# A change to a kernel

A Trainium2 kernel in raw Bass. Each change is traced through the code before it is run; then its result is given, and at the end why.

## The inputs

From the reference program:

~~~python
D_MODEL = 1024
BATCH = 1
SEQ = 256
DEPTH = 1
HEAD_DIM = 64
SWA_HEADS = 8
SWA_KV_HEADS = 2
SWA_WINDOW = 128
SWA_BLOCK = 128
RNN_WIDTH = D_MODEL
RNN_BLOCKS = 16
RNN_BLOCK_WIDTH = RNN_WIDTH // RNN_BLOCKS
RNN_CONV = 4
RGLRU_C = 8.0
MOBA_HEADS = 8
MOBA_BLOCK = 256
MOBA_TOPK = 3
NUM_BUCKETS = 32
MAX_DISTANCE = 2048
D_FF = 2816
FFN_CONV = 3
RMS_EPS = 1e-6
NEG_INF = -1e30
N_BRANCH = 3
SWA_Q = SWA_HEADS * HEAD_DIM
SWA_KV = SWA_KV_HEADS * HEAD_DIM
MOBA_W = MOBA_HEADS * HEAD_DIM
IN_WIDTHS = (SWA_Q, SWA_KV, SWA_KV, RNN_WIDTH, RNN_WIDTH, MOBA_W, MOBA_W, MOBA_W, N_BRANCH * D_MODEL)
IN_OFFSETS = tuple(sum(IN_WIDTHS[:i + 1]) for i in range(len(IN_WIDTHS) - 1))
D_IN = sum(IN_WIDTHS)
D_MIX = SWA_Q + RNN_WIDTH + MOBA_W
DEPTH_2 = 2
CHUNK = 64
MEM_LEN = 256
HEAD_GROUP = 64
A_WIDTH = 384
B_WIDTH = 320
C_WIDTH = 320
MIX_WIDTH = A_WIDTH + B_WIDTH + C_WIDTH
N_MIX_GROUPS = MIX_WIDTH // HEAD_GROUP
C_GROUPS = C_WIDTH // HEAD_GROUP
A_KERNEL = 31
X_HEADS = 4
def setup_inputs(seed=0):
    out = dict(first_inputs(seed))
    for name, value in second_inputs(seed + 1).items():
        if name != "x":
            out[name + "_2"] = value
    return out
def setup_inputs(seed=0):
    import zlib
    import numpy as np
    out = dict(_drawn_inputs(seed))
    spreads = {}
    factors = {'norm_mix': 2.819,
     'qnorm_a': 4.773,
     'knorm_a': 8.0,
     'sinks': 5.302,
     'rnn_conv_b': 4.051,
     'rnn_gate_a_b': 8.0,
     'rnn_gate_x_b': 8.0,
     'qnorm_c': 6.119,
     'knorm_c': 8.0,
     'ffn_conv_b': 4.348,
     'ln_a_g_2': 3.002,
     'ln_a_b_2': 3.082,
     'ln_c_g_2': 3.085,
     'ln_c_b_2': 4.079,
     'norm_x_g_2': 7.356,
     'norm_mem_g_2': 4.947,
     'norm_final_g_2': 8.449,
     'norm_ffn_g_2': 3.677}
    for name, (base, spread) in spreads.items():
        noise = np.random.default_rng([zlib.crc32(name.encode()), seed]).standard_normal(out[name].shape)
        drawn = base * np.exp(spread * noise) if base else spread * noise
        out[name] = __import__('jax').numpy.asarray(drawn.astype(out[name].dtype))
    for name, factor in factors.items():
        out[name] = (out[name] * factor).astype(out[name].dtype)
    return out
~~~

## The kernel

This version passes the check below. Parts that the changes do not touch are left out, as marked.

~~~python
from contextlib import ExitStack
import numpy as np
import concourse.bass as bass
from concourse import mybir
ALU = mybir.AluOpType
ACT = mybir.ActivationFunctionType
F32 = mybir.dt.float32
F32R = mybir.dt.float32r
U32 = mybir.dt.uint32
I32 = mybir.dt.int32
AX_X = mybir.AxisListType.X
P = 128
T = 256
TB = T // P
D = 1024
DC = D // P
# ... lines 17 to 23 left out
NE = 8
# ... lines 25 to 28 left out
RAW = 6
# ... lines 30 to 67 left out
def plan(w):
# ... lines 69 to 103 left out
    for j in range(4):
        for b in range(3):
            dense("g", w_in, [(GL + b * D + j * 256, 256)], "act")
# ... lines 107 to 115 left out
    for l in range(2):
# ... lines 117 to 128 left out
        for j in range(4):
            dense(f"xv{l}", w["w_xkv_2"][l], [(D + j * 256, 256)], "dve")
# ... lines 131 to 143 left out
def build_program(nc, w, onehot, out, bias_dram):
# ... lines 145 to 166 left out
                plain_no[n] = len(plain_no)
            else:
                split_no[n] = len(split_no)
            total[n % RAW] += 16 * len(parts)
            landed_at[n] = total[n % RAW]
            size_of[n] = 256 * max(p[1] + p[2] for p in parts)
            n += 1
    n_split = len(split_no)
    mod_slots = [first_slot[g] for m in ("mod1", "mod2", "mod3") for g in stage_groups[m]]
    ctx = ExitStack()
    with ctx:
        def sb(name, shape, dt=F32):
            return ctx.enter_context(nc.sbuf_tensor(name, shape, dt))
        sems = {}
        def sem(name):
            if name not in sems:
                sems[name] = ctx.enter_context(nc.semaphore(name))
            return sems[name]
        raw = sb("raw", [P, RAW, SLOT])
        whi = sb("whi", [P, SPLIT, SLOT], F32R)
        wlo = sb("wlo", [P, SPLIT, SLOT], F32R)
        xT = sb("xT", [P, DC, T])
        hh = sb("hh", [P, DC, T], F32R)
        hl = sb("hl", [P, DC, T], F32R)
        oph = sb("oph", [P, 24, T], F32R)
        opl = sb("opl", [P, 24, T], F32R)
        work = sb("work", [P, DC, T])
        arena = sb("arena", [P, 5888])
        vec = sb("vec", [P, N_VEC])
        mod = sb("mod", [P, 48])
        gain = sb("gain", [P, DC])
        coef = sb("coef", [P, DC])
        tiny = sb("tiny", [P, 8, DC])
        cact = sb("cact", [P, DC])
        rt = sb("rt", [P, T])
        ident = sb("ident", [P, P])
        ones = sb("ones", [P, P])
        hsel = sb("hsel", [P, 162])
        spread = sb("spread", [P, 512])
        sinks = sb("sinks", [P, 8])
        consts = sb("consts", [P, 4])
        small = sb("small", [P, 2, 8])
        pair = ctx.enter_context(nc.psum_tensor("pair", [P, PAIRS, 2, 512], F32))
        misc = ctx.enter_context(nc.psum_tensor("misc", [P, 4, 512], F32))
        banks = pair[:, :, :, :].rearrange("p a b c -> p (a b) c")
        flag = sb("flag", [1, 1], I32)
        rw = sb("rw", [P, DC, NE])
        logit = sb("logit", [P, TB, NE])
        best = sb("best", [P, TB, 8])
        besti = sb("besti", [P, TB, 8], U32)
        topw = sb("topw", [P, TB, 4])
# ... lines 218 to 223 stand in the diff
            v = arena[:, at:at + size]
            if len(shape) == 1:
                return v
            names = "abc"[:len(shape)]
            return v.rearrange(f"p ({' '.join(names)}) -> p {' '.join(names)}",
                               **{k: s for k, s in zip(names, shape)})
        stage_rows = aview(0, NV, P)
        start_sq = aview(3072, DC, T)
        oh = arena[0:32, 2048:2048 + T]
        relb = arena[0:32, 2400:2400 + NHEAD]
        brow = arena[0:NHEAD, 2560:2560 + 512]
        x_tok = work[:, :, :].rearrange("p a b -> p (a b)").rearrange("p (i d) -> p i d", i=TB)
        qa, ka, qc, kc = aview(0, 4, T), aview(1024, 2, T), aview(1536, 4, T), aview(2560, 4, T)
        va, vc = aview(3584, TB, 128), aview(3840, TB, 512)
        qk = aview(0, 14, T)
        qk_sq = aview(4864, 2, 2, T)
        s_buf = [work[:, 0:2, :].rearrange("p a b -> p (a b)")[:, 0:384],
                 work[:, 2:4, :].rearrange("p a b -> p (a b)")[:, 0:384]]
        pt_buf = [work[:, 4:6, :].rearrange("p a b -> p (a b)")[:, 0:384],
                  aview(4864, 384)]
        bias_buf = [work[:, 6, :].rearrange("p (a b) -> p a b", a=2), work[:, 7, :].rearrange("p (a b) -> p a b", a=2)]
# ... lines 245 to 247 left out
        xrp, yg = aview(0, DC, T + 3), aview(2080, DC, T)
        gw = aview(4128, 2, DC, HD)
        xc = aview(5152, 2, T)
        wmul = [aview(4128, 4, T), banks[:, 0:2, :].rearrange("p a (c t) -> p (a c) t", t=T)]
        tmp2 = aview(5152, 2, T)
        g_sig = aview(0, 2, 6, T)
        mrg = aview(3072, 2, 2, T)
        mrg2 = aview(4096, 2, 2, T)
        acc = aview(0, 3, 2, T)
        sg = aview(1536, 3, T)
        uf = aview(2304, 3, T)
        y8 = aview(0, DC, T)
        yap = aview(2048, 3, T + 30)
        cg = aview(2048 + 858, 3, T)
        prod = aview(2048 + 858 + 768, 3, T + 2)
        vb = aview(2048 + 858 + 768 + 774, 3, T)
        sgm = aview(5216, 2, T)
        vcb = cg
        wflat = work[:, :, :].rearrange("p a b -> p (a b)")
        vtok = wflat[:, 0:768].rearrange("p (i f) -> p i f", i=TB)
        wst = wflat[:, 768:768 + 640].rearrange("p (g j) -> p g j", g=5)
        wsl = wflat[:, 1408:1408 + 640].rearrange("p (g j) -> p g j", g=5)
        gb = aview(5216, 3, P)
        sq3 = cg
        m_tok = work[:, :, :].rearrange("p a b -> p (a b)").rearrange("p (i d) -> p i d", i=TB)
        m_sq = oph[:, 0:8, :].rearrange("p a b -> p (a b)").rearrange("p (i d) -> p i d", i=TB)
        queries, keys_at = [b[:, 0:8, :] for b in (oph, opl)], [b[:, 8:16, :] for b in (oph, opl)]
        values_at = [b[:, 16:24, :].rearrange("p a b -> p (a b)").rearrange("p (i d) -> p i d", i=TB) for b in (oph, opl)]
# ... lines 276 to 287 stand in the diff
        tri = rt[:, 0:P]
        def x_bank(l, h):
            return pair[:, 1 - pair_seq[stage_groups[f"xo{l}"][0]] % PAIRS, h % 2, :]
        def exps(h):
            return 3 * (h + 1) if h < 8 else 24 + 2 * (h - 7)
        def gate_last(j):
            return 1 if j == 0 else 6 * j - 1
        @block.sync
        def _(sp):
            def vector_loads():
                sp.wait_ge(sem("rows_cleared"), 1)
                for name, rows in VEC:
                    r = VROW[name]
                    if name in DOUBLED:
                        for half in (0, 64):
                            sp.dma_start(stage_rows[r % P:r % P + 1, r // P, half:half + 64], w[name])\
                                .then_inc(sem("vec_landed"), 16)
                        continue
                    if name in PIECEWISE:
                        per = rows // 3
                        src = w[name] if len(w[name].shape) == 2 else w[name].rearrange("l k c -> (l k) c")
# ... lines 309 to 316 left out
                    dims = "abc"[:len(flat.shape) - 1]
                    if len(flat.shape) == 1:
                        flat = flat.rearrange("(r p) -> r p", p=P)
                    elif len(flat.shape) == 2:
# ... lines 321 to 332 left out
                sp.dma_start(sinks[:], bass.AP(w["sinks"].tensor, 0, [[0, P], [1, 8]])).then_inc(sem("table_landed"), 16)
# ... lines 334 to 337 left out
            for _, slots, _ in groups:
                for parts, _ in slots:
# ... lines 340 to 345 left out
                    dst = raw[:, n % RAW, :].rearrange("p (c m) -> p c m", m=256)
                    for src, c0, nc_, col, width, at_ in parts:
                        sp.dma_start(dst[:, c0:c0 + nc_, at_:at_ + width],
# ... lines 349 to 352 left out
            def source(e, k):
# ... lines 354 to 359 left out
                return wd[e, row:row + 256, :].rearrange("(c p) m -> p c m", p=P), D
            def load(E, e, k):
                r = (n_dense + k) % RAW
                sp.wait_ge(sem("lo_ready"), E * MOE_SLOTS + (n_split + k - RAW + 1))
# ... lines 364 to 384 left out
        def _(pool):
# ... lines 386 to 390 left out
            link(pool.memset(ident[:], 0.0))
            link(pool.affine_select(out=ident[:], in_=ident[:], compare_op=ALU.not_equal, fill=1.0, base=0,
                                    pattern=[[-1, P]], channel_multiplier=1))
            link(pool.memset(ones[:], 1.0))
# ... lines 395 to 413 left out
            for h in range(NHEAD):
                if h >= 2:
                    pool.wait_ge(sem("att_scores"), h - 1)
                pool.dma_start(bias_buf[h % 2], bass.AP(bias_dram.tensor, h * 512, [[1, P], [P, 2], [1, P]]))\
# ... lines 418 to 424 left out
            for l in range(2):
# ... lines 426 to 436 left out
                for k in range(3):
                    for half in range(2):
# ... lines 439 to 441 left out
                        pool.dma_start(gb[64 * half:64 * half + 64, k, :],
                                       bass.AP(w["gmlp_b_2"].tensor, (l * 5 + g) * P, [[0, 64], [1, P]]))\
# ... lines 444 to 452 left out
            pool.iota(iota, pattern=[[1, P]], base=0, channel_multiplier=0,
                      allow_small_or_imprecise_dtypes=True).then_inc(sem("moe_consts"), 1)
        @block.scalar
        def _(act):
            st = {"hi": 0}
            def ahead(n):
                while st["hi"] <= min(n, n_dense - 1):
# ... lines 460 to 468 left out
                    act.copy(whi[:, i % SPLIT, 0:size], raw[:, s % RAW, 0:size]).then_inc(sem("hi_ready"), 1)
# ... lines 470 to 474 left out
            def norm(name, src, after, shift=None):
# ... lines 476 to 482 left out
                act.activation(rt[:], misc[:, 0, 0:T], ACT.Sqrt, bias=consts[:, 0:1], scale=1.0 / D)\
# ... lines 484 to 486 left out
            def high(name, shift=None):
                k = NORM[name]
                for c in range(DC):
                    act.wait_ge(sem("h_scaled"), DC * k + c + 1)
                    if shift is None:
                        act.copy(hh[:, c], work[:, c]).then_inc(sem("h_hi"), 1)
# ... lines 493 to 495 left out
            def mod_row(j):
                act.wait_ge(sem("plain_used"), j + 1)
                act.copy(mrow(j), banks[0:1, 2 + j % 2, 0:T]).then_inc(sem("mod_row"), 1)
            act.wait_ge(sem("c_landed"), 16)
            act.activation(cact[:], cact[:], ACT.Silu).then_inc(sem("c_ready"), 1)
            for j in range(8):
                mod_row(j)
                if j < 4:
                    act.wait_ge(sem("x_turned"), j + 1)
                    act.copy(xT[:, 2 * j:2 * j + 2, :], banks[:, j % 2, :].rearrange("p (c t) -> p c t", c=2))\
# ... lines 506 to 508 left out
                if j == 5:
                    act.wait_ge(sem("squares_summed"), 1)
                    act.activation(rt[:], misc[:, 0, 0:T], ACT.Sqrt, bias=consts[:, 0:1], scale=1.0 / D)\
# ... lines 512 to 519 left out
            act.activation(tiny[:, 1], tiny[:, 0], ACT.Exp, scale=-1.0).then_inc(sem("act_start"), 1)
# ... lines 521 to 523 left out
            for stage, dst in tiles:
                for j, g in enumerate(stage_groups[stage]):
# ... lines 526 to 529 left out
                    act.copy(dst[:, 2 * j:2 * j + 2, :], ps).then_inc(sem("act_read"), 1)
                    i += 1
            for j, g in enumerate(stage_groups["va"]):
                ps = group(g)
                act.copy(va, ps[:, :, 0:P]).then_inc(sem("act_read"), 1)
            act.wait_ge(sem("qk_ss"), 7)
            act.activation(rt[:], misc[:, 0, 0:T], ACT.Sqrt, bias=consts[:, 0:1], scale=1.0 / HD)\
                .then_inc(sem("root_ready"), 1)
            for j, g in enumerate(stage_groups["vc"]):
                ps = group(g)
                act.copy(vc[:, :, j * 256:(j + 1) * 256], ps).then_inc(sem("act_read"), 1)
# ... lines 541 to 551 left out
            def turned(h):
# ... lines 553 to 555 left out
                act.copy(pt_buf[h % 2], misc[:, 2, 0:384]).then_inc(sem("att_pt_sb"), 1)
            def out_high(i):
                act.wait_ge(sem("att_o"), 2 * i + 2)
                chunk = i if i < 4 else 8 + i
                act.copy(oph[:, chunk], banks[:, i % 2, 0:T]).then_inc(sem("att_out_hi"), 1)
# ... lines 561 to 573 left out
            for j, g in enumerate(stage_groups["xr"]):
                ps = group(g)
                act.copy(xrp[:, 2 * j:2 * j + 2, 3:3 + T], ps).then_inc(sem("act_read"), 1)
# ... lines 577 to 592 left out
            for u in range(DC):
                act.activation(wmul[u // 4][:, u % 4], xrp[:, u, 3:3 + T], ACT.Tanh, scale=coef[:, u:u + 1]).then_inc(sem("rnn_tanh"), 1)
            mod_row(16)
            for u in range(DC):
                act.wait_ge(sem("rnn_tanh"), u + 1)
                act.activation(xrp[:, u, 3:3 + T], xrp[:, u, 3:3 + T], ACT.Exp, scale=coef[:, u:u + 1])\
                    .then_inc(sem("rnn_a"), 1)
            for half in range(2):
                mod_row(17 + half)
                act.wait_ge(sem("rnn_w"), 4 * (half + 1))
                act.activation(wmul[half], wmul[half], ACT.Sqrt, scale=-1.0, bias=consts[:, 1:2]).then_inc(sem("rnn_mult"), 1)
            for half in range(2):
                mod_row(19 + half)
                act.wait_ge(sem("rnn_ob"), half + 1)
                act.copy(oph[:, 4 + 4 * half:8 + 4 * half, :], work[:, 4 * half:4 * half + 4, :]).then_inc(sem("rnn_ob_hi"), 1)
# ... lines 608 to 614 left out
            for j in range(4):
# ... lines 616 to 623 left out
                act.copy(oph[:, 16 + 2 * j:18 + 2 * j, :], mrg[:, j % 2]).then_inc(sem("merged_hi"), 1)
# ... lines 625 to 627 left out
            for j in range(FC + 2):
                if j < FC:
# ... lines 630 to 632 left out
                    for m in range(2):
                        act.activation(acc[:, j % 3, m], ps[:, m], ACT.Identity,
                                       scale=vec[:, fw + 88 + 22 * m + j:fw + 89 + 22 * m + j],
# ... lines 636 to 639 left out
                if j >= 2:
                    act.wait_ge(sem("u_ready"), j - 1)
                    act.copy(oph[:, j - 2], uf[:, (j - 2) % 3]).then_inc(sem("u_hi"), 1)
            for l in range(2):
# ... lines 644 to 653 left out
                act.activation(tiny[:, 1, 0:2], tiny[:, 0, 0:2], ACT.Sqrt, bias=consts[:, 0:1], scale=1.0 / D)\
                    .then_inc(sem("mem_rt"), 1)
                ps = group(stage_groups[f"mix_bg{l}"][0])
                act.copy(y8[:, 3:5, :], ps).then_inc(sem("act_read"), 1)
                ps = group(stage_groups[f"mix_bgcg{l}"][0])
                act.copy(y8[0:64, 5, :], ps[0:64, 0]).then_inc(sem("mix_bg2"), 1)
                act.copy(cg[:, 2, :], ps[:, 1]).then_inc(sem("act_read"), 1)
                ps = group(stage_groups[f"mix_cg{l}"][0])
                act.copy(cg[:, 0:2, :], ps).then_inc(sem("act_read"), 1)
                mg = VROW["norm_mem_g_2"] + DC * l
                for c in range(DC):
                    act.wait_ge(sem("mem_turned"), 4 * l + c // 2 + 1)
                    act.activation(oph[:, c], misc[:, c // 2, (c % 2) * T:(c % 2 + 1) * T], ACT.Copy,
                                   scale=vec[:, mg + c:mg + c + 1]).then_inc(sem("mem_hi"), 1)
# ... lines 668 to 675 left out
                def keys(j):
                    ps = group(stage_groups[f"xk{l}"][j])
                    act.copy(keys_at[0][:, 2 * j:2 * j + 2, :], ps).then_inc(sem("kvq_hi"), 1)
                def values(j):
                    ps = group(stage_groups[f"xv{l}"][j])
                    act.copy(values_at[0][:, :, j * 256:(j + 1) * 256], ps).then_inc(sem("kvq_hi"), 1)
# ... lines 682 to 685 left out
                act.activation(rt[:], misc[:, 1, 0:T], ACT.Sqrt, bias=consts[:, 0:1], scale=1.0 / 320).then_inc(sem("root_ready"), 1)
                keys(1)
                for i in range(TB):
                    act.wait_ge(sem("v_turned"), 2 * l + i + 1)
                    act.copy(vtok[:, i, :], misc[:, 2 + i, 0:384]).then_inc(sem("spatial_ready"), 1)
                keys(2)
                act.wait_ge(sem("ws_turned"), l + 1)
                act.copy(wst[:, 0:4, :], misc[:, 0, :].rearrange("p (g j) -> p g j", g=4)).then_inc(sem("spatial_ready"), 1)
                act.copy(wst[:, 4, :], misc[:, 1, 0:P]).then_inc(sem("spatial_ready"), 1)
# ... lines 695 to 699 left out
                act.activation(rt[:], misc[:, 1, 0:T], ACT.Sqrt, bias=consts[:, 0:1], scale=1.0 / 384).then_inc(sem("root_ready"), 1)
# ... lines 701 to 710 left out
                act.activation(rt[:], misc[:, 0, 0:T], ACT.Sqrt, bias=consts[:, 0:1], scale=1.0 / 64)\
                    .then_inc(sem("root_ready"), 1)
                values(2)
                for c in range(DC):
                    act.wait_ge(sem("y_scaled"), DC * l + c + 1)
                    act.copy(hh[:, c], work[:, c]).then_inc(sem("y_hi"), 1)
                values(3)
                norm(f"x{l}", xT, f"mixout{l}")
                for j, g in enumerate(stage_groups[f"xq{l}"]):
                    ps = group(g)
                    act.copy(queries[0][:, 2 * j:2 * j + 2, :], ps).then_inc(sem("kvq_hi"), 1)
                ahead(first_slot[stage_groups[f"xo{l}"][0]] + 2)
                def xexp(h):
# ... lines 724 to 727 left out
                    for i in range(TB):
                        act.activation(xp[:, b, i], misc[:, b, i * T:(i + 1) * T], ACT.Exp, bias=small[:, b, 2 + i:3 + i],
                                       scale=1.0 / 16, accum_out=small[:, b, 4 + i:5 + i]).then_inc(sem("x_exp"), 1)
                def x_out(h):
                    act.wait_ge(sem("x_o"), 4 * l + h + 1)
                    act.copy(hh[:, 2 * h:2 * h + 2, :], x_bank(l, h).rearrange("p (a b) -> p a b", a=2)).then_inc(sem("xo_hi"), 1)
                xexp(0)
                for h in range(4):
# ... lines 736 to 739 left out
                    act.copy(queries[0][:, 2 * h:2 * h + 2, :], misc[:, 2 + h % 2, :].rearrange("p (a b) -> p a b", a=2))\
# ... lines 741 to 745 left out
                if l == 0:
                    ups2 = stage_groups["up2"]
                    for j in range(FC + 1):
# ... lines 749 to 753 left out
                        if j >= 1:
                            act.wait_ge(sem("dve_read"), reads_at[ups2[j - 1]])
                            act.copy(oph[:, j - 1], uf[:, (j - 1) % 3]).then_inc(sem("u2_hi"), 1)
            ahead(n_dense - 1)
            for q in range(4):
# ... lines 759 to 762 left out
                act.copy(hn_tok[:, q // 2, (q % 2) * 512:(q % 2 + 1) * 512], banks[:, q, :]).then_inc(sem("hn_tok"), 1)
            def moe_hi(E, k):
                r, q = (n_dense + k) % RAW, (n_split + k) % SPLIT
                act.wait_ge(sem(f"landed{r}"), E * (16 * JE) + (total[r] + 16 * (k // RAW + 1)))
                act.wait_ge(sem("slot_used"), E * MOE_SLOTS + (n_split + k - SPLIT + 1))
                act.copy(whi[:, q, :], raw[:, r, :]).then_inc(sem("hi_ready"), 1)
            def moe_expert(e, u, p):
                E, Q = e + NE * p, e + (NE + 1) * p
                st["k"] = 2
                def upto(k):
                    while st["k"] <= k:
                        moe_hi(E, st["k"])
                        st["k"] += 1
                def hidden_hi(j):
                    act.wait_ge(sem("m_hT"), E * JE + (j + 1))
                    act.copy(h_hi[j % 2], misc[:, 1 if j == JE - 1 else 0, :]).then_inc(sem("m_hhi"), 1)
                for j in range(JE):
                    upto(gate_last(j) + 2)
                    act.wait_ge(sem("slot_used"), E * MOE_SLOTS + (n_split + gate_last(j) + 1))
                    act.activation(sil[:, j % 2], pair[:, j % 2, 0, :], ACT.Silu).then_inc(sem("m_sil"), 1)
                    if j >= 1:
# ... lines 784 to 790 stand in the diff
                    act.copy(xg_hi[1 - u][:, half * 512:(half + 1) * 512], misc[:, 1 - half, :]).then_inc(sem("m_xhi"), 1)
# ... lines 792 to 798 stand in the diff
                    act.copy(xg_hi[0][:, half * 512:(half + 1) * 512], misc[:, 1 - half, :]).then_inc(sem("m_xhi"), 1)
                with act.Fori(0, NE // 2) as i:
                    for u in range(2):
                        moe_expert(2 * i + u, u, p)
            moe_hi(0, 0)
            moe_hi(0, 1)
            moe_pass(0)
            act.wait_ge(sem("overflow_known"), 1)
            over = act.value_load(flag[0:1, 0:1], min_val=0, max_val=1)
            with act.If(over > 0):
                moe_pass(1)
            act.wait_ge(sem("moe_added"), 1)
            for c in range(0, DC, 4):
                act.activation(work[:, c:c + 4, :], xT[:, c:c + 4, :], ACT.Square).then_inc(sem("fin_act"), 1)
            act.wait_ge(sem("fin_pe"), 1)
            act.activation(rt[:], misc[:, 0, 0:T], ACT.Sqrt, bias=consts[:, 0:1], scale=1.0 / D).then_inc(sem("fin_act"), 1)
            for i in range(TB):
                for b in range(2):
                    act.wait_ge(sem("fin_pe"), 1 + 2 * i + b + 1)
                    act.copy(hn_tok[:, i, b * 512:(b + 1) * 512], banks[:, 2 * i + b, :]).then_inc(sem("fin_act"), 1)
                act.wait_ge(sem("fin_act"), 3 + 2 * i + 2)
# ... lines 820 to 822 left out
        def _(pe):
# ... lines 824 to 860 left out
            def mod_columns(j):
                pe.wait_ge(sem("mod_row"), j + 1)
                for m in range(2):
                    ins = pe.matmul(misc[:, 3, 2 * j + m:2 * j + m + 1], mrow(j)[:, m * P:(m + 1) * P], ones[0:1, 0:1],
# ... lines 865 to 869 left out
            def mod_half(j, half, lag):
# ... lines 871 to 875 left out
                for c in range(4 * half, 4 * half + 4):
                    ins = pe.matmul(banks[0:1, 2 + j % 2, 0:T], cact[:, c:c + 1], raw[:, n % RAW, c * 256:(c + 1) * 256],
# ... lines 878 to 880 left out
            def sums(k, j, squares=work):
                pe.wait_ge(sem("sq_ready"), 4 * k + j + 1)
                for c in (2 * j, 2 * j + 1):
                    ins = pe.matmul(misc[:, 0, 0:T], ones[:], squares[:, c], start=(c == 0), stop=(c == DC - 1))
# ... lines 885 to 898 left out
            for j in range(8):
                mod_slot(j, 2 if j >= 2 else 0)
                if j < 4:
                    if j >= 2:
                        pe.wait_ge(sem("x_copied"), j - 1)
                    for c in (2 * j, 2 * j + 1):
                        for i in range(TB):
                            ins = pe.transpose(banks[:, j % 2, (c % 2) * T + i * P:(c % 2) * T + (i + 1) * P],
                                               x_tok[:, i, c * P:(c + 1) * P], ident[:])
# ... lines 908 to 910 left out
                if j == 6:
                    pe.wait_ge(sem("vec_landed"), 16 * N_VEC_DMAS)
                    pe.wait_ge(sem("root_ready"), 1)
                    for v in range(NV):
                        pe.transpose(misc[:, v // 4, (v % 4) * P:(v % 4 + 1) * P], stage_rows[:, v, :], ident[:])\
# ... lines 916 to 969 left out
            for h in range(NHEAD):
# ... lines 971 to 973 left out
                for i in range(3):
                    ins = pe.transpose(misc[:, 2, i * P:(i + 1) * P], s_buf[h % 2][:, i * P:(i + 1) * P], ident[:])
# ... lines 976 to 985 left out
                pe.matmul(banks[half, i % 2, 0:T], v[:, 0], pt_buf[h % 2][:, 0:T], start=True, stop=False)
                pe.matmul(banks[half, i % 2, P:T], v[:, 1], pt_buf[h % 2][:, T:384], start=False, stop=True)\
# ... lines 988 to 1036 left out
            for l in range(2):
                k0 = NORM[f"mix{l}"]
                first = True
                for stage in ("mixa", "mix_bg", "mix_bgcg", "mix_cg", "mix_bin", "mix_binuv", "mix_u", "mix_v"):
# ... lines 1041 to 1043 left out
                    if stage == "mix_bgcg":
                        pe.wait_ge(sem("mem_scaled"), 2 * (l + 1))
                        for c in range(DC):
                            for i in range(TB):
                                ins = pe.transpose(misc[:, c // 2, (c % 2) * T + i * P:(c % 2) * T + (i + 1) * P],
                                                   m_tok[:, i, c * P:(c + 1) * P], ident[:])
# ... lines 1050 to 1057 left out
                def over_v(src, bank, name):
                    pe.matmul(misc[:, bank, 0:T], ones[64:128, :], src[64:128, 0], start=True, stop=False)
                    pe.matmul(misc[:, bank, 0:T], ones[:], src[:, 1], start=False, stop=False)
                    pe.matmul(misc[:, bank, 0:T], ones[:], src[:, 2], start=False, stop=True).then_inc(sem(name), 1)
# ... lines 1062 to 1067 left out
                for i in range(TB):
                    for t in range(3):
                        ins = pe.transpose(misc[:, 2 + i, t * P:(t + 1) * P], vb[:, t, i * P:(i + 1) * P], ident[:])
# ... lines 1071 to 1073 left out
                for g in range(5):
                    dst = misc[:, 0, g * P:(g + 1) * P] if g < 4 else misc[:, 1, 0:P]
                    ins = pe.transpose(dst, wsl[:, g, :], ident[:])
# ... lines 1077 to 1087 left out
                for t in range(3):
                    ins = pe.matmul(misc[:, 0, 0:T], ones[:], y8[:, t], start=(t == 0), stop=(t == 2))
# ... lines 1090 to 1092 left out
                for t in range(3):
                    ins = pe.matmul(misc[:, 1, 0:T], ones[:], sq3[:, t], start=(t == 0), stop=(t == 2))
# ... lines 1095 to 1126 left out
                for h in range(4):
# ... lines 1128 to 1131 left out
                    for mc in range(2):
                        for i in range(TB):
                            at = mc * T + i * P
                            ins = pe.transpose(misc[:, 2 + h % 2, at:at + P], xp[:, b, i, mc * P:(mc + 1) * P], ident[:])
# ... lines 1136 to 1159 left out
            for i in range(TB):
                for c in range(DC):
                    ins = pe.transpose(banks[:, 2 * i + c // 4, (c % 4) * P:(c % 4 + 1) * P], work[:, c, i * P:(i + 1) * P], ident[:])
                    if c % 4 == 3:
                        ins.then_inc(sem("hn_turned"), 1)
            pe.wait_ge(sem("picked"), 1)
            pe.wait_ge(sem("moe_consts"), 2)
            sel = pick[:, 0]
            pe.matmul(misc[:, 0, 0:NE], tri, sel[:, 0], start=True, stop=True)
            pe.matmul(misc[:, 0, NE:2 * NE], tri, sel[:, 1], start=True, stop=False)
            pe.matmul(misc[:, 0, NE:2 * NE], ones[:], sel[:, 0], start=False, stop=True)
            pe.matmul(misc[:, 0, 16:16 + NE], ones[:], sel[:, 0], start=True, stop=False)
            pe.matmul(misc[:, 0, 16:16 + NE], ones[:], sel[:, 1], start=False, stop=True).then_inc(sem("ranked"), 1)
            pe.wait_ge(sem("hn_tok"), 4)
            def gather(Q):
                pe.wait_ge(sem("m_gt"), Q + 1)
                for half in range(2):
                    for c in range(4):
                        f = (4 * half + c) * P
                        for i in range(TB):
                            ins = pe.matmul(misc[:, 1 - half, c * P:(c + 1) * P], hn_tok[:, i, f:f + P], place[:, i, :],
                                            start=(i == 0), stop=(i == 1))
# ... lines 1182 to 1192 stand in the diff
                def gate_or_up(j, kind):
                    for half in range(2):
                        k = (0 if j == 0 else 6 * j - 2) + 2 * kind + half
                        q = (n_split + k) % SPLIT
                        pe.wait_ge(sem("lo_ready"), E * MOE_SLOTS + (n_split + k + 1))
                        for c in range(4):
                            x = slice((4 * half + c) * P, (4 * half + c + 1) * P)
                            col = slice(c * 512, (c + 1) * 512)
                            ins = three(pair[:, j % 2, kind, :], whi[:, q, col], wlo[:, q, col], xg_hi[u][:, x], xg_lo[u][:, x],
                                        half == 0 and c == 0, half == 1 and c == 3, True)
                        ins.then_inc(sem("slot_used"), 1)
                def turn(j):
                    pe.wait_ge(sem("m_mul"), E * JE + (j + 3))
                    bank = 1 if j == JE - 1 else 0
                    if j == JE - 1:
                        pe.wait_ge(sem("m_xlo"), Q * 2 + 3)
                    for c in range(4):
                        ins = pe.transpose(misc[:, bank, c * P:(c + 1) * P], sh[:, j % 2, c * P:(c + 1) * P], ident[:])
                    ins.then_inc(sem("m_hT"), 1)
                def down(j):
# ... lines 1213 to 1218 stand in the diff
                        pe.wait_ge(sem("lo_ready"), E * MOE_SLOTS + (n_split + k + 1))
                        for c in range(2):
                            x = slice((2 * half + c) * P, (2 * half + c + 1) * P)
                            for m in range(2):
                                col = slice(c * D + m * 512, c * D + (m + 1) * 512)
                                ins = three(misc[:, 2 + m, :], whi[:, q, col], wlo[:, q, col], h_hi[j % 2][:, x], h_lo[j % 2][:, x],
                                            j == 0 and half == 0 and c == 0, j == JE - 1 and half == 1 and c == 1, True)
                        ins.then_inc(sem("slot_used"), 1)
                for j in range(JE):
                    if j == 0:
                        pe.wait_ge(sem("m_xlo"), Q * 2 + 2)
                        pe.wait_ge(sem("m_added"), Q * 4 + 4)
                        pe.wait_ge(sem("m_mul"), E * JE + 2)
                    elif j == 1:
                        pe.wait_ge(sem("m_mul"), E * JE + 1)
                    else:
                        pe.wait_ge(sem("m_mul"), E * JE + (j + 1))
                    gate_or_up(j, 0)
                    if j >= 1:
                        turn(j - 1)
                    gate_or_up(j, 1)
                    if j >= 1:
                        down(j - 1)
# ... lines 1242 to 1250 stand in the diff
                scatter(Q, 1 - u, E + 1)
                down(JE - 1)
            def moe_pass(p):
                gather((NE + 1) * p)
                with pe.Fori(0, NE // 2) as i:
                    for u in range(2):
                        moe_expert(2 * i + u, u, p)
                pe.wait_ge(sem("m_mul"), NE * (p + 1) * JE + 2)
                pe.wait_ge(sem("m_added"), 4 * ((NE + 1) * p + NE) + 4)
                scatter(0, 1, NE * (p + 1) + 1)
            moe_pass(0)
            pe.wait_ge(sem("overflow_known"), 1)
            over = pe.value_load(flag[0:1, 0:1], min_val=0, max_val=1)
            with pe.If(over > 0):
                pe.wait_ge(sem("m_added"), 4 * (NE + 1) + 4)
                moe_pass(1)
            for c in range(DC):
                if c % 4 == 0:
                    pe.wait_ge(sem("fin_act"), c // 4 + 1)
                ins = pe.matmul(misc[:, 0, 0:T], ones[:], work[:, c], start=(c == 0), stop=(c == DC - 1))
            ins.then_inc(sem("fin_pe"), 1)
            for i in range(TB):
                for c in range(DC):
                    pe.wait_ge(sem("fin_scaled"), c + 1)
                    ins = pe.transpose(banks[:, 2 * i + c // 4, (c % 4) * P:(c % 4 + 1) * P], work[:, c, i * P:(i + 1) * P], ident[:])
# ... lines 1276 to 1278 left out
        def _(dve):
# ... lines 1280 to 1284 left out
            def ahead(n):
                while st["lo"] <= min(n, n_dense - 1):
# ... lines 1287 to 1293 left out
                    dve.tensor_tensor(wlo[:, i % SPLIT, 0:size], raw[:, s % RAW, 0:size],
                                      whi[:, i % SPLIT, 0:size].bitcast(F32), ALU.subtract).then_inc(sem("lo_ready"), 1)
# ... lines 1296 to 1302 left out
            def low(dst, src, hi, name):
                dve.tensor_tensor(dst, src, hi.bitcast(F32), ALU.subtract).then_inc(sem(name), 1)
            def norm(name, src, gains, shift=None):
# ... lines 1306 to 1312 left out
                def lowered(c):
# ... lines 1314 to 1316 left out
                    else:
                        dve.scalar_tensor_tensor(hl[:, c], work[:, c], mod[:, shift + c:shift + c + 1],
                                                 hh[:, c].bitcast(F32), ALU.add, ALU.subtract).then_inc(sem("h_lo"), 1)
# ... lines 1320 to 1403 left out
            def out_low(i):
                chunk = i if i < 4 else 8 + i
                dve.wait_ge(sem("att_out_hi"), i + 1)
                low(opl[:, chunk], banks[:, i % 2, 0:T], oph[:, chunk], "att_out_lo")
# ... lines 1408 to 1523 left out
            for l in range(2):
# ... lines 1525 to 1553 left out
                for c in range(DC):
                    dve.wait_ge(sem("mem_hi"), DC * l + c // 2 * 2 + 2)
                    dve.scalar_tensor_tensor(opl[:, c], misc[:, c // 2, (c % 2) * T:(c % 2 + 1) * T], vec[:, mg + c:mg + c + 1],
                                             oph[:, c].bitcast(F32), ALU.mult, ALU.subtract).then_inc(sem("mem_lo"), 1)
# ... lines 1558 to 1606 left out
                for t in range(3):
# ... lines 1608 to 1610 left out
                    link(dve.tensor_tensor(tmp, ps, gb[p, t, :].unsqueeze(1).to_broadcast([p.stop - p.start, TB, P]), ALU.add))
# ... lines 1612 to 1689 left out
                link(dve.max_index(besti[:, i], best[:, i], logit[:, i]))
            dve.tensor_tensor(topw[:, :, 0], best[:, :, 1], best[:, :, 0], ALU.subtract).then_inc(sem("top_gap"), 1)
            link(dve.tensor_copy(topw[:, :, 2:4], besti[:, :, 0:2]))
            for i in range(TB):
                for k in range(2):
                    ins = dve.tensor_scalar(pick[:, k, i], iota[:, 0:NE], topw[:, i, 2 + k:3 + k], None, ALU.is_equal)
            link(ins)
            dve.wait_ge(sem("top_exp"), 1)
            link(dve.tensor_scalar(topw[:, :, 2], topw[:, :, 1], 1.0, None, ALU.add))
            link(dve.reciprocal(topw[:, :, 3], topw[:, :, 2]))
            link(dve.tensor_tensor(topw[:, :, 2], topw[:, :, 1], topw[:, :, 3], ALU.mult))
            for i in range(TB):
                link(dve.tensor_scalar(comb[:, i], pick[:, 0, i], topw[:, i, 3:4], None, ALU.mult))
                link(dve.scalar_tensor_tensor(comb[:, i], pick[:, 1, i], topw[:, i, 2:3], comb[:, i], ALU.mult, ALU.add))
            dve.tensor_tensor(pick[:, 0], pick[:, 0], pick[:, 1], ALU.add).then_inc(sem("picked"), 1)
            dve.wait_ge(sem("picked"), 1)
            dve.wait_ge(sem("ranked"), 1)
            link(dve.memset(rankm[:], -1e4))
            link(dve.scalar_tensor_tensor(rankm[:, :, 0:NE], misc[:, 0, 0:TB * NE].rearrange("p (i e) -> p i e", i=TB), 1.0,
                                          pick[:, 0], ALU.add, ALU.mult))
            link(dve.tensor_scalar(rankm[:, :, 0:NE], rankm[:, :, 0:NE], -1.0, None, ALU.add))
# ... lines 1711 to 1717 stand in the diff
            def moe_lo(E, k):
# ... lines 1719 to 1731 stand in the diff
                    dve.wait_ge(sem("m_s"), S * 4 + (r + 1))
                    dve.tensor_tensor(xT[:, 2 * r:2 * r + 2, :], banks[:, r, :].rearrange("p (a b) -> p a b", a=2),
                                      xT[:, 2 * r:2 * r + 2, :], ALU.add).then_inc(sem("m_added"), 1)
            def moe_expert(e, u, p):
                E, Q = e + NE * p, e + (NE + 1) * p
                st["k"] = 2
                def upto(k):
                    while st["k"] <= k:
                        moe_lo(E, st["k"])
                        st["k"] += 1
                def hidden_lo(j):
                    dve.wait_ge(sem("m_hhi"), E * JE + (j + 1))
                    low(h_lo[j % 2], misc[:, 1 if j == JE - 1 else 0, :], h_hi[j % 2], "m_hlo")
                for j in range(JE):
                    upto(gate_last(j) + 2)
# ... lines 1747 to 1755 stand in the diff
                    dve.tensor_tensor(sh[:, j % 2, :], pair[:, j % 2, 1, :], sil[:, j % 2], ALU.mult).then_inc(sem("m_mul"), 1)
                upto(MOE_SLOTS - 1)
                for half in range(2):
                    dve.wait_ge(sem("m_xhi"), Q * 2 + (3 + half))
                    low(xg_lo[1 - u][:, half * 512:(half + 1) * 512], misc[:, 1 - half, :],
                        xg_hi[1 - u][:, half * 512:(half + 1) * 512], "m_xlo")
# ... lines 1762 to 1774 stand in the diff
                with dve.Fori(0, NE // 2) as i:
                    for u in range(2):
                        moe_expert(2 * i + u, u, p)
                added((NE + 1) * p + NE)
            moe_lo(0, 0)
            moe_lo(0, 1)
            dve.wait_ge(sem("hn_turned"), 4)
            moe_pass(0)
            over = dve.value_load(flag[0:1, 0:1], min_val=0, max_val=1)
            with dve.If(over > 0):
                moe_pass(1)
                dve.wait_ge(sem("m_added"), 8 * (NE + 1) + 4)
            dve.wait_ge(sem("m_added"), 4 * (NE + 1) + 4)
            dve.memset(small[:, 1, 3:4], 0.0).then_inc(sem("moe_added"), 1)
            dve.wait_ge(sem("fin_act"), 3)
            link(dve.reciprocal(rt[:], rt[:]))
            for c in range(DC):
                dve.scalar_tensor_tensor(work[:, c], xT[:, c], col("norm_final_g_2", c), rt[:], ALU.mult, ALU.mult)\
                    .then_inc(sem("fin_scaled"), 1)
_INS = ['x', 'c', 'w_mod', 'b_mod', 'norm_mix', 'norm_ffn', 'w_in', 'qnorm_a', 'knorm_a', 'sinks', 'rnn_conv_w',
        'rnn_conv_b', 'rnn_gate_a_w', 'rnn_gate_a_b', 'rnn_gate_x_w', 'rnn_gate_x_b', 'rnn_lambda', 'qnorm_c',
# ... lines 1796 to 1800 left out
def lay_out(nc, inputs):
    arrays, w = {}, {}
    for name in _INS:
        a = np.ascontiguousarray(inputs[name])
        arrays[f"in_{name}_dram"] = a
        w[name] = nc.dram_tensor(f"in_{name}_dram", a.shape, mybir.dt.from_np(a.dtype), kind="ExternalInput").ap()
    arrays["bucket_onehot_dram"] = bucket_onehot()
    onehot = nc.dram_tensor("bucket_onehot_dram", (32, T), F32, kind="ExternalInput").ap()
    out = nc.dram_tensor("out_0_dram", (1, T, D), F32, kind="ExternalOutput").ap()
# ... lines 1810 to 1819 left out
~~~

## The check

Each version is built for the chip and then run in the instruction-level simulator with its race detector on. The run must end, and the outputs must be finite and agree with the reference within bounds. A version can fail by a data race, a semaphore race, a deadlock, NaN or inf, wrong values, a read of memory that it has not written, or a refusal by the build. The simulator fills memory that was never written with NaN and refuses most reads of bytes that still belong to an earlier tile.

## Change 1, to the kernel above

~~~diff
--- before.py
+++ after.py
@@ -218,6 +218,8 @@
         pick = sb("pick", [P, 2, TB, NE])
         comb = sb("comb", [P, TB, NE])
         rankm = sb("rankm", [P, TB, NE + 2])
+        weigh = sb("weigh", [P, TB])
+        weigh_slot = sb("weigh_slot", [P, 1])
         block = ctx.enter_context(nc.Block())
         def aview(at, *shape):
             size = int(np.prod(shape))
@@ -276,12 +278,11 @@
         xp = aview(0, 2, 2, T)
         hn_tok = aview(0, TB, D)
         place = wflat[:, 128:384].rearrange("p (i s) -> p i s", i=TB)
-        place_w = wflat[:, 384:640].rearrange("p (i s) -> p i s", i=TB)
-        comb_t = wflat[:, 640:1152].rearrange("p (b t) -> p b t", b=2)
-        ye = aview(2048, D)
         sil, sh = aview(3072, 2, 512), aview(4096, 2, 512)
         ohf, olf = oph[:, :, :].rearrange("p a b -> p (a b)"), opl[:, :, :].rearrange("p a b -> p (a b)")
         xg_hi, xg_lo = [ohf[:, b * D:(b + 1) * D] for b in range(2)], [olf[:, b * D:(b + 1) * D] for b in range(2)]
+        ye_hi, ye_lo = ohf[:, 3 * D:4 * D], olf[:, 3 * D:4 * D]
+        comb_t = [ohf[:, 4 * D + b * T:4 * D + (b + 1) * T] for b in range(2)]
         h_hi = [ohf[:, 2 * D + b * 512:2 * D + (b + 1) * 512] for b in range(2)]
         h_lo = [olf[:, 2 * D + b * 512:2 * D + (b + 1) * 512] for b in range(2)]
         iota = aview(5120, P)
@@ -784,7 +785,9 @@
                         hidden_hi(j - 1)
                     if j == 4:
                         act.wait_ge(sem("m_ct"), E + 1)
-                        act.copy(comb_t[:, u], misc[:, 1, 0:T]).then_inc(sem("m_c"), 1)
+                        act.copy(comb_t[u], misc[:, 1, 0:T]).then_inc(sem("m_c"), 1)
+                        act.wait_ge(sem("m_yl"), E + 1)
+                        act.copy(weigh_slot[:], misc[:, 1, T:T + 1]).then_inc(sem("m_w"), 1)
                 upto(MOE_SLOTS - 1)
                 for half in range(2):
                     act.wait_ge(sem("m_x"), Q * 2 + (3 + half))
@@ -792,7 +795,9 @@
                 hidden_hi(JE - 1)
                 upto(MOE_SLOTS + 1)
                 act.wait_ge(sem("slot_used"), E * MOE_SLOTS + (n_split + MOE_SLOTS))
-                act.copy(ye, misc[:, 2:4, :].rearrange("p a b -> p (a b)")).then_inc(sem("m_yc"), 1)
+                act.wait_ge(sem("m_w"), E + 1)
+                act.activation(ye_hi, misc[:, 2:4, :].rearrange("p a b -> p (a b)"), ACT.Copy, scale=weigh_slot[:])\
+                    .then_inc(sem("m_yc"), 1)
             def moe_pass(p):
                 for half in range(2):
                     act.wait_ge(sem("m_x"), 2 * (NE + 1) * p + half + 1)
@@ -1182,11 +1187,13 @@
                     ins.then_inc(sem("m_x"), 1)
             def scatter(S, cb, E):
                 pe.wait_ge(sem("m_yc"), E)
+                pe.wait_ge(sem("m_yl"), E)
                 pe.wait_ge(sem("m_c"), E)
                 for r in range(4):
                     for m in range(2):
                         f = (2 * r + m) * P
-                        ins = pe.matmul(banks[:, r, m * T:(m + 1) * T], ye[:, f:f + P], comb_t[:, cb], start=True, stop=True)
+                        pe.matmul(banks[:, r, m * T:(m + 1) * T], ye_hi[:, f:f + P], comb_t[cb], start=True, stop=False)
+                        ins = pe.matmul(banks[:, r, m * T:(m + 1) * T], ye_lo[:, f:f + P], comb_t[cb], start=False, stop=True)
                     ins.then_inc(sem("m_s"), 1)
             def moe_expert(e, u, p):
                 E, Q = e + NE * p, e + (NE + 1) * p
@@ -1213,6 +1220,7 @@
                     pe.wait_ge(sem("m_hlo"), E * JE + (j + 1))
                     if j == 0:
                         pe.wait_ge(sem("m_yc"), E + 1)
+                        pe.wait_ge(sem("m_yl"), E + 1)
                     for half in range(2):
                         k = (6 * j + 8 if j < JE - 1 else 6 * j + 4) + half
                         q = (n_split + k) % SPLIT
@@ -1242,9 +1250,12 @@
                     if j == 3:
                         pe.wait_ge(sem("m_gw"), E + 1)
                         for i in range(TB):
-                            ins = pe.transpose(misc[:, 1, i * P:(i + 1) * P], place_w[:, i, :], ident[:])
+                            pe.transpose(misc[:, 1, i * P:(i + 1) * P], place[:, i, :], ident[:])
+                        for i in range(TB):
+                            ins = pe.matmul(misc[:, 1, T:T + 1], place[:, i, :], weigh[:, i:i + 1], start=(i == 0), stop=(i == TB - 1))
                         ins.then_inc(sem("m_ct"), 1)
                 pe.wait_ge(sem("m_c"), E + 2)
+                pe.wait_ge(sem("m_w"), E + 1)
                 pe.wait_ge(sem("m_hlo"), E * JE + (JE - 1))
                 gather(Q + 1)
                 turn(JE - 1)
@@ -1711,7 +1722,12 @@
             link(dve.tensor_reduce(small[:, 0, 0:1], misc[:, 0, 16:16 + NE], AX_X, ALU.max))
             link(dve.tensor_scalar(small[:, 0, 1:2], small[:, 0, 0:1], float(P), None, ALU.is_gt))
             dve.tensor_copy(flag[0:1, 0:1], small[0:1, 0, 1:2]).then_inc(sem("overflow_known"), 1)
-            dve.memset(ye, 0.0).then_inc(sem("m_yc"), 1)
+            def zeroed(t):
+                n = t.shape[-1] // P
+                return dve.tensor_scalar(t.rearrange("p (c m) -> p c m", m=P), ones[:].unsqueeze(1).to_broadcast([P, n, P]), 0.0,
+                                         None, ALU.mult)
+            zeroed(ye_hi).then_inc(sem("m_yc"), 1)
+            zeroed(ye_lo).then_inc(sem("m_yl"), 1)
             dve.memset(small[:, 1, 0:1], 0.0).then_inc(sem("m_c"), 1)
             dve.memset(small[:, 1, 1:2], 0.0).then_inc(sem("m_mul"), 2)
             dve.memset(small[:, 1, 2:3], 0.0).then_inc(sem("m_added"), 4)
@@ -1719,13 +1735,9 @@
                 r, q = (n_dense + k) % RAW, (n_split + k) % SPLIT
                 dve.wait_ge(sem("hi_ready"), E * MOE_SLOTS + (n_split + k + 1))
                 dve.tensor_tensor(wlo[:, q, :], raw[:, r, :], whi[:, q, :].bitcast(F32), ALU.subtract).then_inc(sem("lo_ready"), 1)
-            def placed(dst, e, weighted, name):
+            def placed(dst, e, name):
                 for i in range(TB):
-                    if weighted:
-                        ins = dve.tensor_scalar(dst[:, i], iota, rankm[:, i, bass.ds(e, 1)], comb[:, i, bass.ds(e, 1)],
-                                                ALU.is_equal, ALU.mult)
-                    else:
-                        ins = dve.tensor_scalar(dst[:, i], iota, rankm[:, i, bass.ds(e, 1)], None, ALU.is_equal)
+                    ins = dve.tensor_scalar(dst[:, i], iota, rankm[:, i, bass.ds(e, 1)], None, ALU.is_equal)
                 ins.then_inc(sem(name), 1)
             def added(S):
                 for r in range(4):
@@ -1747,9 +1759,10 @@
                     if j >= 1:
                         hidden_lo(j - 1)
                     if j == 2:
-                        placed(place_w, e, True, "m_gw")
+                        dve.tensor_copy(weigh[:].rearrange("p (i o) -> p i o", o=1), comb[:, :, bass.ds(e, 1)]).then_inc(sem("m_gw"), 1)
                     if j == 5:
-                        placed(place, e + 1, False, "m_gt")
+                        dve.wait_ge(sem("m_ct"), E + 1)
+                        placed(place, e + 1, "m_gt")
                     upto(gate_last(j) + 4)
                     dve.wait_ge(sem("slot_used"), E * MOE_SLOTS + (n_split + gate_last(j) + 3))
                     dve.wait_ge(sem("m_sil"), E * JE + (j + 1))
@@ -1762,13 +1775,16 @@
                 hidden_lo(JE - 1)
                 added(Q)
                 upto(MOE_SLOTS + 1)
+                dve.wait_ge(sem("m_yc"), E + 2)
+                dve.scalar_tensor_tensor(ye_lo, misc[:, 2:4, :].rearrange("p a b -> p (a b)"), weigh_slot[:], ye_hi.bitcast(F32),
+                                         ALU.mult, ALU.subtract).then_inc(sem("m_yl"), 1)
             def moe_pass(p):
                 if p:
                     dve.tensor_scalar(rankm[:, :, 0:NE], rankm[:, :, 0:NE], -float(P), None, ALU.add).then_inc(sem("pass_ready"), 1)
                     dve.wait_ge(sem("pass_ready"), 2)
-                dve.memset(comb_t[:, 1], 0.0).then_inc(sem("pass_ready"), 1)
+                zeroed(comb_t[1]).then_inc(sem("pass_ready"), 1)
                 dve.wait_ge(sem("pass_ready"), 1 + 2 * p)
-                placed(place, 0, False, "m_gt")
+                placed(place, 0, "m_gt")
                 for half in range(2):
                     dve.wait_ge(sem("m_xhi"), 2 * (NE + 1) * p + half + 1)
                     low(xg_lo[0][:, half * 512:(half + 1) * 512], misc[:, 1 - half, :], xg_hi[0][:, half * 512:(half + 1) * 512], "m_xlo")
~~~

### Trace

1. Hunks in order.
 - Two new SBUF tiles: `weigh` [P,2] and `weigh_slot` [P,1].
 - Views: `place_w` and `ye` go; `ye_hi`/`ye_lo` are columns 3072..4095 of `oph`/`opl`; `comb_t` is a list at columns 4096..4351 and 4352..4607 of `oph`.
 - ACT j==4: copies to `comb_t[u]`, waits `m_yl`, copies misc bank 1 column 256 to `weigh_slot`, increments `m_w`.
 - ACT expert end: waits `m_w`; a scaled Copy writes `ye_hi`.
 - PE `scatter`: waits `m_yl`; hi and lo matmuls.
 - PE `down(0)`: waits `m_yl`.
 - PE j==3: transposes `place`, adds two one-column matmuls; waits `m_w` before `gather`.
 - DVE: `zeroed` for `ye_hi`, `ye_lo`, later `comb_t[1]`; `placed` loses its weighted form.
 - DVE j==2 copies `comb` into `weigh`; j==5 waits `m_ct`; the expert end writes `ye_lo`, increments `m_yl`.

2. Views. `oph` has 24*256 = 6144 columns. `xg_hi` holds 0..2047 and `h_hi` 2048..3071, so 3072..4607 is disjoint from them and in bounds. Do earlier users still hold it? Layer 1's keys and values (`keys_at`, `values_at`) are the last to hold it, and PE reads them before the PE matmul that increments `ranked`. DVE waits `ranked` before `zeroed`, and the skill page on TensorE says matmuls complete in program order. The old contents are finished. The two new tiles hold 12 bytes a partition.

3. Legality. `zeroed` multiplies a broadcast of `ones` by 0.0; `ones` was set to 1.0 by Pool long before, so zero results, not NaN. Shapes for `ye_hi`: 1024//128 = 8, [P,8,P] both sides; for `comb_t[1]`: 256//128 = 2. The scaled Copy with an SBUF `[P,1]` scale is the form of the `mem_hi` step. `ye_lo` has one PSUM tensor and one SBUF tensor plus a pointer scalar, within the one-PSUM-tensor limit in the Trainium skill's PSUM page. The scatter operands are F32R on both sides; `place` with `weigh` is F32 on both. These close.

4. Algebra. Is the weight on the right axis? `matmul(misc[:, 1, T:T + 1], place[:, i, :], weigh[:, i:i + 1])` gives, for slot s, the sum over tokens t of place[t,s]*weigh[t]: the weight of the token in that slot, zero for an empty slot. The down output has slots on partitions, so `scale=weigh_slot` scales rows. The transposed `place` is 0/1 with slots on partitions and tokens free. The scatter yields the output feature by token, with weight applied once. `ye_lo = psum*weight - ye_hi` keeps the low part. Values hold.

5. Which expert does `place` describe at j==3? Pass start: `placed(place, 0, "m_gt")`, then `gather`. In expert e=0 it is still 0 at j==3, replaced with 1 only at j==5, then gathered. For e=7, j==3 sees 7 and j==5 reads column 8 of `rankm`, whose memset gave -1e4; `rankm` has 10 columns. Does the j==5 write overtake the transposes? `dve.wait_ge(sem("m_ct"), E + 1)` stands in front, and `m_ct` rides on the last one-column matmul, after the transposes and the earlier gather in PE order. It closes.

6. `weigh`. DVE writes it in expert E, j==2. PE read it in E-1, and DVE had waited `m_ct` at E in E-1, j==5. PE reads after `m_gw` >= E+1, one increment per expert. `comb` was written with linked DVE instructions and is visible by then.

7. `weigh_slot`. ACT writes it at E, j==4 after `m_yl` >= E+1. `m_yl` counts one from `zeroed(ye_lo)` and one per finished expert: E=0 needs 1, has 1; E=3 needs 4, given by expert 2; E=15 needs 16. The DVE reader of E-1 is the instruction that increments it. The DVE read in E follows `m_yc` >= E+2, from the ACT instruction that itself waited `m_w` >= E+1.

8. Bank 1 of misc. Transposes cover columns 0..255, the one-column matmuls column 256. The start flag clears bits of the whole bank, not data, and the transposes accumulate nothing afterwards. Does PE return to bank 1 while ACT is reading column 256? Turns for j < JE-1 use bank 0; `gather(Q + 1)` comes behind `m_c` >= E+2 and `m_w` >= E+1. No collision.

9. Banks 2 and 3. DVE now reads them after ACT. ACT finished by `m_yc`, and PE's next `down(0)` waits `m_yl` >= E+2 in that expert's numbering (E+1 with E one larger). Closed.

10. `ye_hi`, `ye_lo`, `comb_t` reuse. ACT writes `ye_hi` after `slot_used` of the last slot, from `down(JE - 1)`, issued after `scatter(Q, 1 - u, E + 1)`. DVE writes `ye_lo` after `added(Q)`, which waits the four `m_s` of that scatter. `comb_t[u]` was last read by the scatter of E-1, before `m_ct` of E. First scatter: `m_c` >= 1 can come from the small memset before `comb_t[1]` is zeroed. Is that a race? The zeroing increments `pass_ready`, DVE waits it before `placed`, and PE's first `gather` waits `m_gt`. So PE is behind it. In pass 1 the old rows meet a zeroed `comb_t[1]`, after `added` of the last scatter; no double addition.

11. Scatter groups: in bank r, m=0 runs start and stop, then m=1 starts; the second start clears bits only after the first pair is complete.

12. Deadlock. PE j==3 needs `m_gw` (DVE j==2), `down(2)` with slot 21 and `hidden_lo(2)` (DVE j==3). DVE's `upto(21)` needs ACT's slot 21, converted by ACT j==4 `upto(25)` ahead of its `m_ct` wait. DVE j==5 waits `m_ct` afterwards, with nothing of its own owed to PE j==3. At the end, DVE waits `m_yc` after `hidden_lo(JE - 1)` and its last `moe_lo`; ACT needs only `m_w` and PE's last down. Final scatter of pass 0 asks `m_yl` >= 9: 1+8 = 9; pass 1 asks 17: 1+16. No cycle.

13. Weighing. No step leaves a fault. The riskiest new access is DVE's late read of misc banks 2 and 3 with `weigh_slot`, closed by `pe.wait_ge(sem("m_yl"), E + 1)` in `down(0)` and ACT's wait on the same semaphore. Left-out constants such as SPLIT and JE are unchanged. The forecast is a pass.

Verdict before the run: it passes the check (chance of passing: 87 in 100).

### Result

The version passed the check. It also gave the right result on a Trainium2 chip.

## Why change 1 passed

A near version read memory that it had not written, or went out of bounds:

~~~text
RuntimeError: Attempt to read data for sbuf tensor oph (id: 13) accessed memory that's potentially conflicting with
  - opf (line 191, 
~~~

From that version to this one:

~~~diff
--- before.py
+++ after.py
@@ -189,6 +189,4 @@
         hh = sb("hh", [P, DC, T], F32R)
         hl = sb("hl", [P, DC, T], F32R)
-        with nc.sbuf_tensor("opf", [P, 2, 24 * T], F32) as opf:
-            pass
         oph = sb("oph", [P, 24, T], F32R)
         opl = sb("opl", [P, 24, T], F32R)
@@ -1725,6 +1723,10 @@
             link(dve.tensor_scalar(small[:, 0, 1:2], small[:, 0, 0:1], float(P), None, ALU.is_gt))
             dve.tensor_copy(flag[0:1, 0:1], small[0:1, 0, 1:2]).then_inc(sem("overflow_known"), 1)
-            dve.memset(opf[:, 0, 3 * D:4 * D], 0.0).then_inc(sem("m_yc"), 1)
-            dve.memset(opf[:, 1, 3 * D:4 * D], 0.0).then_inc(sem("m_yl"), 1)
+            def zeroed(t):
+                n = t.shape[-1] // P
+                return dve.tensor_scalar(t.rearrange("p (c m) -> p c m", m=P), ones[:].unsqueeze(1).to_broadcast([P, n, P]), 0.0,
+                                         None, ALU.mult)
+            zeroed(ye_hi).then_inc(sem("m_yc"), 1)
+            zeroed(ye_lo).then_inc(sem("m_yl"), 1)
             dve.memset(small[:, 1, 0:1], 0.0).then_inc(sem("m_c"), 1)
             dve.memset(small[:, 1, 1:2], 0.0).then_inc(sem("m_mul"), 2)
@@ -1781,5 +1783,5 @@
                     dve.tensor_scalar(rankm[:, :, 0:NE], rankm[:, :, 0:NE], -float(P), None, ALU.add).then_inc(sem("pass_ready"), 1)
                     dve.wait_ge(sem("pass_ready"), 2)
-                dve.memset(opf[:, 0, 4 * D + T:4 * D + 2 * T], 0.0).then_inc(sem("pass_ready"), 1)
+                zeroed(comb_t[1]).then_inc(sem("pass_ready"), 1)
                 dve.wait_ge(sem("pass_ready"), 1 + 2 * p)
                 placed(place, 0, "m_gt")
~~~

The easiest place to break was the start value of `ye_hi`, `ye_lo` and `comb_t[1]`. The first `scatter` reads all three before any expert has written them for this use.

`zeroed(ye_hi)`, `zeroed(ye_lo)` and `zeroed(comb_t[1])` write zeros through views of `oph` and `opl` themselves. The factor `ones` was filled long before, so the product is a finite 0. `m_yc` and `m_yl` order the first two before the scatter. `pass_ready` and then `m_gt` put the third ahead of PE's first `gather`.

The near version opened `opf` in a `with` that closed at once, then allocated `oph` and `opl`. It zeroed by `dve.memset(opf[:, 0, 3 * D:4 * D], 0.0)` and two like lines. Its message says that a read of `oph` touched memory potentially conflicting with `opf`, so those bytes counted as another tensor's.

The rule comes from the check and the message: for most reads, the bytes must be written under the tensor that is later read. The printed part of the message names neither the reading instruction nor the columns. The read is likely the first `scatter` of `ye_hi`.

The new reuse also holds. `pe.wait_ge(sem("m_yl"), E + 1)` in `down(0)` keeps PE off banks 2 and 3 until DVE has formed `ye_lo`.

The trace in hindsight. The forecast was right. Steps 2 and 3 decided it: the columns are disjoint, and `zeroed` writes `ye_hi`, `ye_lo` and `comb_t[1]` with real zeros. Neither asked under which tensor's name the bytes are written, which is the near version's fault; step 13 put the main risk at the banks instead.

Step 12 is false in "ACT needs only `m_w` and PE's last down": ACT first runs `upto(MOE_SLOTS + 1)`, whose `moe_hi` also waits on `landed{r}` and earlier `slot_used` counts.

The recounted values agree: 12 bytes, column 8 of 10, slot 21, and `m_yl` at 9 and 17. Step 12 rests partly on left-out `SPLIT`, `JE` and load lines. The simulator run settles its deadlock doubt for that run; the chip result was right as well.

To carry over. When a change moves a buffer into part of an existing SBUF tensor and zeroes it first, check that the zeroing writes through that same tensor, not through a closed tensor that shares its address, and that it precedes the first read.
